# A change to a kernel

A Trainium2 kernel in raw Bass. Each change is traced through the code before it is run; then its result is given, and at the end why.

## The inputs

From the reference program:

~~~python
D_MODEL = 1024
BATCH = 1
SEQ = 512
DEPTH = 2
CHUNK = 64
Q_BLOCK = 128
N_HEADS = 8
QK_NOPE_DIM = 128
QK_ROPE_DIM = 64
V_HEAD_DIM = 128
Q_LORA_RANK = 512
KV_LORA_RANK = 256
ROPE_THETA = 10000.0
MAX_POS_OFFSET = 16384
CONV_WIDTH = 3
D_FF = ((8 * D_MODEL // 3 + 255) // 256) * 256
RMS_EPS = 1e-6
N_MLA_LAYERS = (DEPTH + 1) // 2
N_CONV_LAYERS = DEPTH // 2
MLA_IN_DIM = Q_LORA_RANK + KV_LORA_RANK + QK_ROPE_DIM
kernel_name = "hybrid_mla_shortconv_swiglu_trunk"
_drawn_inputs = setup_inputs
def setup_inputs(seed: int = 0) -> dict:
    key = jax.random.key(seed)
    ks = jax.random.split(key, 24)
    def w(k, shape, fan_in):
        return jax.random.normal(k, shape, jnp.float32) * (fan_in ** -0.5)
    def gain(k, shape):
        return 1.0 + 0.05 * jax.random.normal(k, shape, jnp.float32)
    x = jax.random.normal(ks[0], (BATCH, SEQ, D_MODEL), jnp.float32)
    offset = jax.random.randint(ks[1], (BATCH, 1), 0, MAX_POS_OFFSET, dtype=jnp.int32)
    positions = (offset + jnp.arange(SEQ, dtype=jnp.int32)[None, :]).astype(jnp.int32)
    L_a, L_b = N_MLA_LAYERS, N_CONV_LAYERS
    return {
        "x": x,
        "positions": positions,
        "mla_norm": gain(ks[2], (L_a, D_MODEL)),
        "mla_w_in": w(ks[3], (L_a, D_MODEL, MLA_IN_DIM), D_MODEL),
        "mla_g_cq": gain(ks[4], (L_a, Q_LORA_RANK)),
        "mla_g_ckv": gain(ks[5], (L_a, KV_LORA_RANK)),
        "mla_w_uq": w(ks[6], (L_a, Q_LORA_RANK, N_HEADS * (QK_NOPE_DIM + QK_ROPE_DIM)), Q_LORA_RANK),
        "mla_w_ukv": w(ks[7], (L_a, KV_LORA_RANK, N_HEADS * (QK_NOPE_DIM + V_HEAD_DIM)), KV_LORA_RANK),
        "mla_w_o": w(ks[8], (L_a, N_HEADS * V_HEAD_DIM, D_MODEL), N_HEADS * V_HEAD_DIM),
        "conv_norm": gain(ks[9], (L_b, D_MODEL)),
        "conv_w_in": w(ks[10], (L_b, D_MODEL, 3 * D_MODEL), D_MODEL),
        "conv_w": w(ks[11], (L_b, CONV_WIDTH, D_MODEL), CONV_WIDTH),
        "conv_w_out": w(ks[12], (L_b, D_MODEL, D_MODEL), D_MODEL),
        "ffn_norm": gain(ks[13], (DEPTH, D_MODEL)),
        "ffn_w_gate": w(ks[14], (DEPTH, D_MODEL, D_FF), D_MODEL),
        "ffn_w_up": w(ks[15], (DEPTH, D_MODEL, D_FF), D_MODEL),
        "ffn_w_down": w(ks[16], (DEPTH, D_FF, D_MODEL), D_FF),
        "final_norm": gain(ks[17], (D_MODEL,)),
    }
def setup_inputs(seed=0):
    import zlib
    import numpy as np
    out = dict(_drawn_inputs(seed))
    spreads = {}
    factors = {'mla_norm': 3.256,
     'mla_g_cq': 5.611,
     'mla_g_ckv': 3.639,
     'ffn_norm': 3.196,
     'conv_norm': 4.398}
    for name, (base, spread) in spreads.items():
        noise = np.random.default_rng([zlib.crc32(name.encode()), seed]).standard_normal(out[name].shape)
        drawn = base * np.exp(spread * noise) if base else spread * noise
        out[name] = __import__('jax').numpy.asarray(drawn.astype(out[name].dtype))
    for name, factor in factors.items():
        out[name] = (out[name] * factor).astype(out[name].dtype)
    return out
~~~

## The kernel

This version passes the check below. Parts that the changes do not touch are left out, as marked.

~~~python
from collections import Counter
from contextlib import ExitStack, contextmanager
import math
import numpy as np
import concourse.bass as bass
from concourse import mybir
F32 = mybir.dt.float32
F32R = mybir.dt.float32r
I32 = mybir.dt.int32
ALU = mybir.AluOpType
ACT = mybir.ActivationFunctionType
AX_X = mybir.AxisListType.X
ds = bass.ds
P = 128
SEQ = 512
TOK = SEQ // P
D = 1024
KD = D // P
HEADS, NOPE, ROPE, VDIM = 8, 128, 64, 128
QRANK, KVRANK = 512, 256
KQ, KKV = QRANK // P, KVRANK // P
# ... lines 22 to 26 left out
HALF = ROPE // 2
SLOT = KD * 2 * P
PAIRS = HEADS // 2
DOWN_K = [range(0, 8), range(8, 16), range(16, KF)]
UQ_N = KQ * 2 * (NOPE + ROPE)
# ... lines 32 to 34 left out
LAST_K = [range(0, 8), range(8, 14), range(14, KF)]
# ... lines 36 to 46 left out
QN, QR = 0, 2 * SEQ
# ... lines 48 to 50 left out
MASK_K = PT[0]
MID_TILES = -(-(PT[1] + TOK * PT_STEP) // SEQ)
# ... lines 53 to 57 left out
X_PAIR = X_FORMS * HT
# ... lines 59 to 67 left out
MID_AT = [i * MID_TILES * TILE_BYTES + PLACE for i in range(2)]
# ... lines 69 to 79 left out
FIRST_PIECES = [(int(k0 >= 5), (k0 - 5 * (k0 >= 5)) * FIRST_N, (k1 - 5 * (k0 >= 5)) * FIRST_N) for k0, k1 in FIRST_K]
X_BY_ACT = 2
WARM_UP = 13
MASKED = -float(2.0 ** 93)
Q_BANKS, K_BANKS, V_BANKS, TURNED, HEAD_BANKS = (4, 5, 6), (1, 2), (4, 5), ((7, 0, 1, 3), (7, 0, 6, 0)), (3, 7)
LATENT_BANKS, KEY_BANK, CQ_BANKS = (4, 5), 6, (1, 2, 0, 3)
W_O_BANKS, DOWN_BANKS, CONV_OUT_BANKS = ((4, 5), (2, 6)), ((4, 5), (6, 7)), ((0, 1), (2, 3))
# ... lines 87 to 92 left out
    for _ in range(2):
# ... lines 94 to 98 left out
class Tally:
    def __init__(self):
        self.base, self.here, self.per, self.i = Counter(), Counter(), {}, None
    def add(self, name, k=1):
        self.here[name] += k
        return self.now(name)
    def now(self, name):
        n = self.base[name] + self.here[name]
        per = self.per.get(name, 0)
        return n if self.i is None or not per else self.i * per + n
# ... lines 109 to 123 left out
def build(nc, x, head_in, positions, weights_in, out):
    with ExitStack() as ctx:
# ... lines 126 to 139 left out
        mid_hi, mid_lo = (placed(n, at, MID_TILES * SEQ) for n, at in zip(("mid_hi", "mid_lo"), MID_AT))
# ... lines 141 to 155 left out
        second = [placed(f"second{h}", SECOND_AT[h], SEQ) for h in range(2)]
# ... lines 157 to 165 left out
        ident, ones = sb("ident", P), sb("ones", P)
# ... lines 167 to 171 left out
        bank = [ctx.enter_context(nc.psum_tensor(f"bank{b}", [P, SEQ], F32)) for b in range(8)]
# ... lines 173 to 176 left out
        def tile(t, m, n=SEQ):
            return t[:, m * SEQ:m * SEQ + n]
        first_raw = placed("first_raw", MID_AT[0], KD * FIRST_N, F32)
        x_tokens = [work[:, j % 3 * D:(j % 3 + 1) * D] for j in range(TOK)]
        query_squares = [acc[:, :], sq[:, :], work[:, 3 * SEQ:4 * SEQ], work[:, 4 * SEQ:5 * SEQ]]
# ... lines 182 to 204 left out
        OWN, OTHER = ([[slice(half + g * HALF, half + (g + 1) * HALF) for half in (0, ROPE)] for g in order] for order in ((0, 1), (1, 0)))
# ... lines 206 to 222 left out
        chunk_done = [sem(f"chunk_done{s}") for s in range(2)]
        drained = [sem(f"drained{b}") for b in range(8)]
        operand_ready = sem("operand_ready")
        hi_taken = sem("hi_taken")
        squared = sem("squared")
        taps_started = sem("taps_started")
        query_squares_added = sem("query_squares_added")
# ... lines 230 to 240 left out
        masks_cleared, query_mask, key_mask = sem("masks_cleared"), sem("query_mask"), sem("key_mask")
# ... lines 242 to 244 left out
        rope_ready = sem("rope_ready")
# ... lines 246 to 248 left out
        first_query_done = sem("first_query_done")
# ... lines 250 to 273 left out
        def _(sp):
            T = Tally()
            def load(s, c, n=SLOT, unused=False):
                k = T.add(f"slot{s}")
# ... lines 278 to 281 left out
            def loads(c0, rounds, sizes):
                per = len(sizes)
                with T.loop(sp, rounds, slot0=per // 2, slot1=per // 2) as i:
                    for k, n in enumerate(sizes):
# ... lines 286 to 304 left out
            for c, n in [(4, UQ_N), (5, UKV_N)]:
                load(c % 2, c, n)
            c = loads(6, PAIRS - 1, [UQ_N, UKV_N])
# ... lines 308 to 313 left out
            for k, n in enumerate(LAST_N):
# ... lines 315 to 319 left out
            for half, ready in ((1, right_ready), (0, left_ready)):
                sp.wait_ge(ready, TOK)
                sp.dma_start(out[(TOK - 1) * P:, half * SEQ:(half + 1) * SEQ], y_half(TOK - 1, half)).then_inc(out_stored, 16)
            sp.wait_ge(out_stored, 16 * (TOK + 1))
        @block.gpsimd
        def _(pool):
# ... lines 326 to 332 left out
            do(pool.memset(ident[:, :], 0.0))
            pool.affine_select(out=ident[:, :], in_=ident[:, :], compare_op=ALU.not_equal, fill=1.0, base=0,
                               pattern=[[-1, P]], channel_multiplier=1).then_inc(ident_made, 1)
            def add_query_squares(m):
                pool.wait_ge(squared, m + 1)
                if m > 1:
                    pool.wait_ge(query_squares_added, m - 1)
                pool.tensor_tensor(acc[:, :], acc[:, :], query_squares[m], ALU.add).then_inc(query_squares_added, 1)
            add_query_squares(1)
            key, turned_key, part = tile(work, 0), tile(work, 1), tile(work, 2)
            pool.wait_ge(trig_done, 3)
            pool.wait_ge(drained[KEY_BANK], 1)
            do(pool.tensor_tensor(turned_key, key, cos[:, :], ALU.mult))
# ... lines 346 to 360 stand in the diff
            T = Tally()
            T.add("slot0", 3)
            T.add("slot1", 3)
            split(0, UQ_N)
            T.add("rope")
            with T.loop(pool, PAIRS - 1, slot0=1, slot1=1, rope=1):
                split(1, UKV_N)
                pool.wait_ge(rope_ready, T.add("rope"))
                split(0)
            split(1)
        @block.tensor
        def _(pe):
            T = Tally()
            def open_bank(b):
                wait(pe, drained[b], T.add(f"b{b}") - 1)
            def taken(b):
                pe.wait_ge(drained[b], T.now(f"b{b}"))
# ... lines 378 to 381 left out
            def slot(s, c0):
# ... lines 383 to 388 left out
            def chunk(s, banks, buf, ks=range(KD), first=True, last=True, ready=None, n0=0):
                pe.wait_ge(w_split[s], T.add(f"slot{s}"))
                if first:
                    for b in banks:
                        open_bank(b)
                k_tiles(s, banks, buf, ks, first, last, ready, n0).then_inc(chunk_done[s], 1)
            def k_tiles(s, banks, buf, ks, first, last, ready=None, n0=0):
                for n, k in enumerate(ks):
# ... lines 397 to 400 left out
                    for m, b in enumerate(banks):
                        mm = product(bank[b][:, :], slot(s, ((n0 + n) * len(banks) + m) * P), operand(buf, k),
                                     first and n == 0, last and n == len(ks) - 1)
                return mm
            def stat(b, tiles):
                if tiles:
                    pe.wait_ge(squares_added, T.add("added", tiles))
                open_bank(b)
                pe.matmul(bank[b][:, :], ones[:, :], acc[:, :], start=True, stop=True).then_inc(stat_summed, 1)
            def token_stat(b, squares):
                open_bank(b)
# ... lines 412 to 414 left out
            def spread(b, diagonals):
                open_bank(b)
# ... lines 417 to 421 left out
            for _ in range(WARM_UP):
# ... lines 423 to 426 left out
            for b in first_banks:
                open_bank(b)
            terms = [((w_hi[0], a_hi), (piece_hi, hi_taken)), ((w_lo[0], a_hi), (piece_split[0],)),
                     ((w_hi[0], a_lo), (operand_ready,))]
            for n, ((w_of, x_of), needed) in enumerate(terms):
                for semaphore in needed:
                    pe.wait_ge(semaphore, 1)
                for m, b in enumerate(first_banks):
                    pe.matmul(bank[b][:, :], w_of[:, m * P:(m + 1) * P], tile(x_of, 0), start=n == 0, stop=False, skip_group_check=True)
            for i, (k0, k1) in list(enumerate(FIRST_K))[1:]:
                s, c0, _ = FIRST_PIECES[i]
                pe.wait_ge(piece_split[i], 1)
                mm = k_tiles(s, first_banks, A, range(k0, k1), k0 == 0, k1 == KD, 0, n0=c0 // FIRST_N)
                if i >= 3:
                    mm.then_inc(chunk_done[s], 1)
            pe.wait_ge(w_split[0], T.add("slot0"))
            for b in CQ_BANKS[:2]:
                open_bank(b)
            k_tiles(0, CQ_BANKS[:2], A, range(2), True, False)
            pe.wait_ge(latent_added, 1)
            token_stat(7, acc)
            k_tiles(0, CQ_BANKS[:2], A, range(2, 6), False, False, n0=2)
            spread(7, sq)
            spread(0, acc)
            k_tiles(0, CQ_BANKS[:2], A, range(6, KD), False, True, n0=6).then_inc(chunk_done[0], 1)
            pe.wait_ge(w_split[1], T.add("slot1"))
            for b in CQ_BANKS[2:]:
                open_bank(b)
            k_tiles(1, CQ_BANKS[2:], A, range(KD // 2), True, False).then_inc(operands_half_read, 1)
            k_tiles(1, CQ_BANKS[2:], A, range(KD // 2, KD), False, True, n0=KD // 2).then_inc(chunk_done[1], 1)
            query_latents = [(b, T.now(f"b{b}")) for b in CQ_BANKS]
            made = KD
            def key(s, h):
                b = K_BANKS[h]
                open_bank(b)
                for k in range(KKV):
                    mm = product(bank[b][:, :], slot(s, (k * 4 + h) * P), operand(LATENT, k), k == 0, k == KKV - 1)
# ... lines 464 to 476 stand in the diff
                    mm.then_inc(first_query_done, 1)
                if m == 1:
                    mm.then_inc(chunk_done[s], 1)
            def values(s):
                for j in range(TOK):
                    b = V_BANKS[j // 2]
                    if j % 2 == 0:
                        open_bank(b)
                    for k in range(KKV):
                        c = tuple(t[:, k * SEQ + j * P:k * SEQ + (j + 1) * P] for t in LATENT)
                        wv = tuple(t[:, (k * 4 + 2) * P:(k * 4 + 4) * P] for t in (w_hi[s], w_lo[s]))
                        mm = product(bank[b][:, j % 2 * 2 * VDIM:(j % 2 + 1) * 2 * VDIM], c, wv, k == 0, k == KKV - 1)
                mm.then_inc(chunk_done[s], 1)
            def scores():
                queries = [T.now("b4") - 1, T.now("b5") - 1]
                keys = [T.now(f"b{b}") for b in K_BANKS]
                pe.wait_ge(rope_ready, T.add("rope"))
                pe.wait_ge(second_ready, T.add("second", 4))
                for h in range(2):
                    pe.wait_ge(drained[Q_BANKS[h]], queries[h])
                    pe.wait_ge(drained[K_BANKS[h]], keys[h])
                    for qi in range(TOK):
                        L = (qi + 1) * P
                        open_bank(qi)
                        o = bank[qi][:, 0:L]
                        qn = tuple(t[:, QN + h * SEQ + qi * P:QN + h * SEQ + (qi + 1) * P] for t in MID)
                        qr, second_qr = (t[:, qi * P:(qi + 1) * P] for t in (MID[h][:, QR:QR + SEQ], second[h]))
                        product(o, qn, tuple(t[:, KN + h * SEQ:KN + h * SEQ + L] for t in MID), True, False)
                        pe.matmul(o, qr, tile(a_hi, KQ + KKV, L), start=False, stop=False, skip_group_check=True)
                        pe.matmul(o, second_qr, tile(a_lo, KQ + KKV + h, L), start=False, stop=True,
                                  skip_group_check=True).then_inc(scores_done, 1)
            def turn(h, tiles):
                for qi in tiles:
                    pe.wait_ge(probs_ready, T.add("probs"))
                    b = TURNED[h][qi]
                    open_bank(b)
                    for j in range(qi + 1):
                        p0 = PROB[h][qi] + j * P
                        tr = pe.transpose(bank[b][:, j * P:(j + 1) * P], work[:, p0:p0 + P], ident[:, :])
                    tr.then_inc(probs_turned, 1)
                return [(TURNED[h][qi], T.now(f"b{TURNED[h][qi]}")) for qi in tiles]
            def heads(turned, values_taken):
                for b, n in values_taken:
                    pe.wait_ge(drained[b], n)
                for h, o in enumerate(HEAD_BANKS):
                    for b, n in turned[h]:
                        pe.wait_ge(drained[b], n)
                    open_bank(o)
                    for j in range(TOK):
                        v0, p0, n = VV + (j * 2 + h) * VDIM, PT[h] + j * SEQ, SEQ - j * P
                        mm = product(bank[o][:, j * P:], tuple(t[:, v0:v0 + VDIM] for t in MID),
# ... lines 528 to 544 stand in the diff
            with T.loop(pe, PAIRS - 1, slot0=1, slot1=1, rope=1, second=4, probs=8, **ROUND_USES):
                values_taken = [(b, T.now(f"b{b}")) for b in V_BANKS]
                scores()
                pe.wait_ge(w_split[0], T.add("slot0"))
                query(0, 2)
                query(0, 0)
                turned0 = turn(0, range(TOK))
                query(0, 1)
                turned1 = turn(1, (0, 1))
                pe.wait_ge(w_split[1], T.add("slot1"))
                key(1, 0)
                turned1 += turn(1, (2, 3))
                key(1, 1)
                heads((turned0, turned1), values_taken)
                values(1)
            values_taken = [(b, T.now(f"b{b}")) for b in V_BANKS]
            scores()
            def output(s, m, ks):
                b = W_O_BANKS[s][m]
                if ks[0] == 0:
                    open_bank(b)
                for k in ks:
                    mm = product(bank[b][:, :], slot(s, (k * 2 + m) * P), operand(HEAD_OUT, k), k == 0, k == HEADS - 1)
                return mm
            early, half = range(HEADS - 2), (HEADS - 2) // 2
# ... lines 570 to 575 left out
            output(1, 0, early[:half])
            turned1 = turn(1, (0, 1))
            output(1, 0, early[half:])
            turned1 += turn(1, (2, 3))
            heads((turned0, turned1), values_taken)
            output(1, 1, early[:half])
            for b in HEAD_BANKS:
                taken(b)
            last_two = range(HEADS - 2, HEADS)
            output(0, 0, last_two)
            output(0, 1, last_two).then_inc(chunk_done[0], 1)
            output(1, 1, early[half:])
            output(1, 0, last_two)
            output(1, 1, last_two).then_inc(chunk_done[1], 1)
# ... lines 590 to 601 left out
            def winograd(s, b0, x_of=x_block, sums_of=None):
# ... lines 603 to 610 left out
                pe.wait_ge(w_split[s], T.add(f"slot{s}"))
                for b in range(b0, b0 + 4):
                    open_bank(b)
# ... lines 614 to 623 left out
                block_product(p, blocks, 0, X_T3, False).then_inc(chunk_done[s], 1)
            def last_tiles(s, banks, ks, ready=None):
                pe.wait_ge(w_split[s], T.add(f"slot{s}"))
                for m, b in enumerate(banks):
# ... lines 628 to 631 left out
                    mm.then_inc((tile_summed, chunk_done[s])[m], 1)
            def whole(s, b, n, k):
                return product(bank[b][:, :], slot(s, n * 2 * P), operand(INNER, k), k == 0, False)
            def half(s, h, n, k):
                return product(bank[HALF_BANKS[h]][:, 0:HT], slot(s, (n * 2 + 1) * P),
                               tuple(half_of(t, h) for t in operand(INNER, k)), k == 0, False)
            def last_pair(s, b, ks, ends):
                pe.wait_ge(w_split[s], T.add(f"slot{s}"))
# ... lines 640 to 652 left out
                mm.then_inc(chunk_done[s], 1)
            def ffn(made, last=False):
# ... lines 655 to 662 left out
                def down_chunk(c):
                    banks, ks = DOWN_BANKS[c // 3], DOWN_K[c % 3]
                    if c % 3 < 2:
                        chunk(c % 2, banks, INNER, ks, c % 3 == 0, False, ready=made if c < 3 else None)
                    else:
                        pe.wait_ge(w_split[c % 2], T.add(f"slot{c % 2}"))
                        for m, b in enumerate(banks):
# ... lines 670 to 673 left out
                            mm.then_inc((tile_summed, chunk_done[c % 2])[m], 1)
# ... lines 675 to 704 left out
            for s, ks in ((0, range(6)), (1, range(2))):
                pe.wait_ge(w_split[s], T.add(f"slot{s}"))
# ... lines 707 to 709 left out
            k_tiles(0, CONV_OUT_BANKS[0], CONV_IN, range(6, KD), False, True, ready=made, n0=6).then_inc(chunk_done[0], 1)
            k_tiles(1, CONV_OUT_BANKS[1], CONV_IN, range(2, KD), False, True, n0=2).then_inc(chunk_done[1], 1)
# ... lines 712 to 750 left out
        def _(act):
            T = Tally()
            def split(s, n=SLOT):
                k = T.add(f"slot{s}")
                act.wait_ge(raw_loaded[s], (k - 1) * 16)
                act.wait_ge(chunk_done[s], k - 1)
                act.activation(w_hi[s][:, 0:n], raw[s][:, 0:n], ACT.Copy).then_inc(hi_split[s], 1)
# ... lines 758 to 760 left out
            def token_rms_of(b, width):
                act.wait_ge(stat_summed, T.add("stat"))
                act.activation(token_rms[:, :], bank[b][:, 0:TOK], ACT.Sqrt, bias=eps[:, 0:1], scale=1.0 / width).then_inc(drained[b], 1)
            def take(dst, src, scale=1.0):
                act.activation(dst, src, ACT.Copy, scale=scale).then_inc(hi_taken, 1)
            def square(src, dst, ring):
                if ring:
                    wait(act, squares_added, max(0, T.add("added") - ring))
                act.activation(dst, src, ACT.Square).then_inc(squared, 1)
# ... lines 770 to 772 left out
            def take_x(ms):
                for m in ms:
                    for i, (m0, _) in enumerate(FIRST_K):
                        if m == m0:
                            act.wait_ge(x_loaded[i], 16)
                    take(tile(a_hi, m), tile(xT, m), gain("mla_norm", m))
# ... lines 779 to 787 left out
            for i, ks in enumerate(FIRST_K):
                first_split(i)
                take_x(range(*ks))
# ... lines 791 to 798 left out
            act.wait_ge(chunk_done[1], 1)
# ... lines 800 to 804 left out
            act.wait_ge(drained[7], T.add("b7"))
# ... lines 806 to 808 left out
            act.activation(sq[:, :], bank[7][:, :], ACT.Copy).then_inc(drained[7], 1)
            act.wait_ge(rms_spread, 2)
            act.activation(rstd[:, :], bank[0][:, :], ACT.Copy).then_inc(drained[0], 1)
# ... lines 812 to 816 left out
            idle_sqrt()
            for t, b in enumerate(LATENT_BANKS):
                act.wait_ge(drained[b], T.add(f"b{b}"))
                take(tile(LATENT[0], t), tile(work, KQ + t))
            split(0, UQ_N)
            for m in range(2):
                square(bank[CQ_BANKS[m]][:, :], query_squares[m], 0)
            def query_latents(ms):
                for m in ms:
                    take(tile(a_hi, m), bank[CQ_BANKS[m]][:, :], gain("mla_g_cq", m))
            act.wait_ge(operands_half_read, 1)
# ... lines 828 to 833 stand in the diff
            act.wait_ge(key_rest, 1)
# ... lines 835 to 855 stand in the diff
                    take(tile(mid_hi[:, VV:], h), bank[b][:, :])
            def exps(h):
                for qi in range(TOK):
                    act.wait_ge(max_ready, T.add("max"))
                    k, L = h * TOK + qi, (qi + 1) * P
                    act.activation(work[:, PROB[h][qi]:PROB[h][qi] + L], bank[qi][:, 0:L], ACT.Exp, bias=exp_bias[:, k:k + 1],
                                   scale=query_scale[:, qi:qi + 1], accum_out=row_sum[:, k:k + 1]).then_inc(drained[qi], 1)
            def normalised(h):
                for qi in range(TOK):
                    act.wait_ge(inverse_ready, T.add("inverse"))
                    k, pr = h * TOK + qi, work[:, PROB[h][qi]:PROB[h][qi] + (qi + 1) * P]
                    act.activation(pr, pr, ACT.Copy, scale=row_inv[:, k:k + 1]).then_inc(probs_ready, 1)
            def turned(h, tiles):
                for qi in tiles:
                    act.wait_ge(probs_turned, T.add("turned"))
                    take(turned_view(mid_hi, h, qi), turned_bank(h, qi))
            def rotary_queries():
                act.wait_ge(rotated, T.add("rotated"))
                for h in range(2):
                    take(tile(MID[h][:, QR:], 0), tile(work, 5))
            def second_queries():
# ... lines 877 to 893 stand in the diff
                normalised(0)
                split(1, UKV_N)
                exps(1)
                normalised(1)
                turned(0, range(TOK))
                turned(1, (0, 1))
                queries(0)
                turned(1, (2, 3))
                keys()
                rotary_queries()
                split(0)
                second_queries()
                values(1)
# ... lines 907 to 915 left out
            def conv_scaled(k):
                if k > 1:
                    act.wait_ge(x_split, T.now("x") + k - 1)
# ... lines 919 to 924 left out
            def conv_operands(c):
                ks = {9: (0, 1), 10: (2,), 11: (3,)}.get(c, ())
                for k in ks:
                    conv_scaled(k)
                for k in ks:
                    conv_tail_hi(k)
            def residuals(banks, per, sizes, norm=None, also=None):
                chunks = KD // 2 * per
                for c in range(chunks):
# ... lines 934 to 938 left out
                    if c % per == per - 1:
                        for h, b in enumerate(banks[pair % len(banks)]):
                            act.wait_ge(result_added, T.add("result"))
                            T.add(f"b{b}")
                            square(tile(xT, 2 * pair + h), tile(work, 4 + h), 2)
                    if also:
                        also(c)
            def x_operands(k, banks, norm, split_next):
                buf, half = x_form[k % 2], X_PAIR // 2
                def part_hi(n):
                    cols = slice(k * X_PAIR + n * half, k * X_PAIR + (n + 1) * half)
                    act.activation(x_hi[:, cols], buf[:, n * half:(n + 1) * half], ACT.Copy).then_inc(x_hi_made, 1)
                if k < K_PAIRS - 1:
                    split_next()
                if k > 1:
                    act.wait_ge(x_split, T.now("x") + 2 * (k - 1))
                for h, b in enumerate(banks):
                    act.wait_ge(drained[b], T.add(f"b{b}"))
# ... lines 957 to 959 left out
                for h in range(2):
                    square(tile(xT, 2 * k + h), tile(work, 4 + h), 2)
# ... lines 962 to 970 left out
            def blocks_hi(s):
                k = T.add(f"slot{s}")
                act.wait_ge(formed[s], T.add(f"formed{s}"))
                act.wait_ge(chunk_done[s], k - 1)
# ... lines 975 to 981 left out
            def copy_last(g, s):
                b = (GATE_BANK, UP_BANK)[g]
                act.wait_ge(drained[b + 2], T.add(f"b{b + 2}"))
                act.wait_ge(chunk_done[s], T.now(f"slot{s}"))
                act.activation(copies[g][0], bank[b][:, 0:HT], ACT.Copy).then_inc(drained[b], 1)
# ... lines 987 to 1024 left out
            def down_copies_of(s):
                for n in (1, 5, 6):
                    down_copy(n)
                act.wait_ge(chunk_done[s], T.now(f"slot{s}"))
                act.activation(down_copies["last"], bank[0][:, 0:HT], ACT.Copy).then_inc(drained[0], 1)
# ... lines 1030 to 1054 left out
            def ffn(layer):
# ... lines 1056 to 1059 left out
                act.wait_ge(drained[1], T.add("b1"))
# ... lines 1061 to 1093 left out
            act.activation(rstd[:, :], bank[6][:, :], ACT.Sqrt, bias=eps[:, 0:1], scale=1.0 / D).then_inc(drained[6], 1)
# ... lines 1095 to 1122 left out
            def half_rms(h):
                act.wait_ge(stat_summed, T.add("stat"))
                act.activation(token_rms[:, 2 * h:2 * h + 2], bank[6][:, 2 * h:2 * h + 2], ACT.Sqrt, bias=eps[:, 0:1],
                               scale=1.0 / D).then_inc(drained[6], 1)
# ... lines 1127 to 1139 left out
        def _(v):
# ... lines 1141 to 1144 left out
            def settle():
                v.wait_ge(step, T.now("step"))
            def drain(b, instruction):
                instruction.then_inc(drained[b], 1)
                T.add(f"b{b}")
# ... lines 1150 to 1152 left out
            def all_ready():
                v.wait_ge(operand_ready, T.now("operand"))
            def landed(*banks):
                for b in banks:
                    v.wait_ge(drained[b], T.now(f"b{b}"))
            def done(s):
                v.wait_ge(chunk_done[s], T.now(f"slot{s}"))
            def split(s, n=SLOT):
                v.wait_ge(hi_split[s], T.add(f"slot{s}") - 1)
                v.tensor_tensor(w_lo[s][:, 0:n], raw[s][:, 0:n], w_hi[s][:, 0:n], ALU.subtract).then_inc(w_split[s], 1)
# ... lines 1163 to 1171 left out
            def clear_acc():
                wait(v, squares_added, T.now("added"))
                do(v.memset(acc[:, :], 0.0))
                settle()
            def add_squares(buffers):
                for buf in buffers:
                    wait(v, squares_added, T.now("added"))
# ... lines 1179 to 1181 left out
            def inverse_rms(b):
                v.wait_ge(rms_done, T.add("rms"))
                drain(b, v.reciprocal(rstd[:, :], bank[b][:, :]))
                landed(b)
            def scaled(m, b):
                drain(b, v.tensor_tensor(tile(work, m), bank[b][:, :], rstd[:, :], ALU.mult))
            def taken():
                v.wait_ge(hi_taken, T.add("taken"))
            def lo(dst, src, hi):
                return v.tensor_tensor(dst, src, hi, ALU.subtract)
            def rotate(dst, tmp, src, b=None):
                do(v.tensor_tensor(dst, src, cos[:, :], ALU.mult))
                for to, of in SWAPPED:
                    part = v.tensor_tensor(tmp[to, :], src[of, :], sin[of, :], ALU.mult)
                    if to.start and b is not None:
                        drain(b, part)
# ... lines 1198 to 1203 left out
            def diagonals(dst, scale):
                for j in range(TOK):
                    v.tensor_scalar(dst[:, j * P:(j + 1) * P], ident[:, :], scale[:, j:j + 1], None, ALU.mult).then_inc(token_scales, 1)
# ... lines 1207 to 1211 left out
            mask_k = mid_lo[:, MASK_K:MASK_K + SEQ]
            for t in (*second, mask_k):
                v.memset(t[:, :].bitcast(F32), 0.0).then_inc(masks_cleared, 1)
# ... lines 1215 to 1217 left out
            def x_rest(ms):
                for m in ms:
                    taken()
                    ready(v.scalar_tensor_tensor(tile(a_lo, m), tile(xT, m), gain("mla_norm", m), tile(a_hi, m).bitcast(F32),
                                                 ALU.mult, ALU.subtract))
            for i, ks in enumerate(FIRST_K):
                first_split(i)
                x_rest(range(*ks))
# ... lines 1226 to 1228 left out
            def less_turns(unit):
                do(v.tensor_scalar(turns, angle, 1.0 / (2 * math.pi * unit), ROUND, ALU.mult, ALU.add))
# ... lines 1231 to 1233 left out
                for part in two_pi_parts():
                    do(v.scalar_tensor_tensor(angle, turns, -part * unit, angle, ALU.mult, ALU.add))
# ... lines 1236 to 1239 left out
            do(v.tensor_scalar(angle, angle, vec[:, FREQ:FREQ + 1], None, ALU.mult))
# ... lines 1241 to 1247 left out
            small(v.tensor_tensor(x_scale2[:, :], x_scale[:, :], x_scale[:, :], ALU.mult))
            v.wait_ge(stat_summed, 1)
            drain(7, v.tensor_tensor(latent_sum[:, :], bank[7][:, 0:TOK], x_scale2[:, :], ALU.mult))
            v.wait_ge(rms_done, T.add("rms"))
            small(v.reciprocal(latent_scale[:, :], latent_rms[:, :]))
            small(v.tensor_tensor(latent_scale[:, :], latent_scale[:, :], x_scale[:, :], ALU.mult))
            v.wait_ge(ident_made, 1)
            diagonals(sq, latent_scale)
            diagonals(acc, x_scale)
            split(1)
            less_turns(1.0)
            v.tensor_scalar(angle, angle, PI_BELOW, -PI_BELOW, ALU.min, ALU.max).then_inc(angles_ready, 1)
            v.wait_ge(drained[7], T.add("b7"))
            for t, b in enumerate(LATENT_BANKS):
                drain(b, v.scalar_tensor_tensor(tile(work, KQ + t), bank[b][:, :], gain("mla_g_ckv", t), sq[:, :], ALU.mult, ALU.mult))
            v.wait_ge(drained[0], T.add("b0"))
            scaled(0, KEY_BANK)
            for t in range(KKV):
# ... lines 1266 to 1272 stand in the diff
            T.add("squared", KQ)
            def keys():
# ... lines 1275 to 1291 stand in the diff
                for h in range(2):
                    for half in (0, ROPE):
                        own_dims, other = (slice(half + g * HALF, half + (g + 1) * HALF) for g in (h, 1 - h))
                        ins = v.tensor_copy(tile(MID[h][:, QR:], 0)[other, :], rest[own_dims, :])
                ins.then_inc(rope_ready, 1)
            def values():
                for h, b in enumerate(V_BANKS):
                    taken()
                    drain(b, lo(tile(mid_lo[:, VV:], h), bank[b][:, :], tile(mid_hi[:, VV:], h)))
            def row_maxima(h):
                for qi in range(TOK):
                    k, L = h * TOK + qi, (qi + 1) * P
# ... lines 1304 to 1306 left out
                    v.tensor_scalar(exp_bias[:, k:k + 1], row_max[:, k:k + 1], query_scale[:, qi:qi + 1], -1.0,
                                    ALU.mult, ALU.mult).then_inc(max_ready, 1)
            def inverse_sums(h):
                for qi in range(TOK):
                    k = h * TOK + qi
                    v.wait_ge(drained[qi], T.add(f"b{qi}"))
                    v.reciprocal(row_inv[:, k:k + 1], row_sum[:, k:k + 1]).then_inc(inverse_ready, 1)
            def turned(h, tiles):
                for qi in tiles:
                    taken()
                    drain(TURNED[h][qi], lo(turned_view(mid_lo, h, qi), turned_bank(h, qi), turned_view(mid_hi, h, qi)))
            def heads(o):
                for h, b in enumerate(HEAD_BANKS):
                    v.wait_ge(head_done, T.add("heads"))
                    do(v.tensor_copy(HEAD_OUT[0][:, ds(o + h * SEQ, SEQ)], bank[b][:, :]))
                settle()
                for h, b in enumerate(HEAD_BANKS):
                    hi_t, lo_t = (t[:, ds(o + h * SEQ, SEQ)] for t in HEAD_OUT)
                    drain(b, lo(lo_t, bank[b][:, :], hi_t))
# ... lines 1326 to 1353 stand in the diff
                inverse_sums(0)
                row_maxima(1)
                inverse_sums(1)
                turned(0, range(TOK))
                v.wait_ge(rope_ready, T.now("rope"))
                rotate_queries()
                turned(1, (0, 1))
                queries()
                turned(1, (2, 3))
                keys()
                rotary_queries()
                T.add("slot0")
                T.add("slot1")
                heads(i * (2 * SEQ))
                values()
# ... lines 1369 to 1376 left out
            def add_result(b, m):
                drain(b, v.tensor_tensor(at(xT, m), bank[b][:, :], at(xT, m), ALU.add))
            def add_scaled(b, m):
                t = tile(work, b % 2)
                drain(b, v.tensor_tensor(t, bank[b][:, :], rstd[:, :], ALU.mult))
# ... lines 1382 to 1384 left out
            def added():
                v.wait_ge(result_added, T.now("result"))
# ... lines 1387 to 1413 left out
            def x_rest_of(k, n):
                half = X_PAIR // 2
                cols, own = slice(k * X_PAIR + n * half, k * X_PAIR + (n + 1) * half), slice(n * half, (n + 1) * half)
                v.wait_ge(x_hi_made, T.add("x"))
                v.tensor_tensor(x_lo[:, cols], x_form[k % 2][:, own], x_hi[:, cols], ALU.subtract).then_inc(x_split, 1)
            def mixer_out(all_banks):
                for c in range(K_PAIRS):
                    banks = all_banks[c % 2]
                    done(c % 2)
                    for h, b in enumerate(banks):
# ... lines 1424 to 1432 left out
            def forms(s):
# ... lines 1434 to 1436 left out
                v.wait_ge(raw_loaded[s], T.now(f"slot{s}") * 16)
                wait(v, sums_split[1 - s], T.now(f"sums{1 - s}"))
# ... lines 1439 to 1444 left out
            def forms_split(s, sums_of=None):
                v.wait_ge(hi_split[s], T.add(f"slot{s}") - 1)
# ... lines 1447 to 1450 left out
            def plain_round():
# ... lines 1452 to 1459 left out
                for b in range(2):
                    v.wait_ge(silu_done, T.add("silu"))
                    drain(2 + b, v.tensor_tensor(tile(inner, b), bank[2 + b][:, :], tile(work, 3 + b), ALU.mult))
                landed(2, 3)
            def gate_times_rms(m, banks):
                landed(*banks)
                t = tile(work, 3 + m)
                v.tensor_tensor(t, t, rstd[:, :], ALU.mult).then_inc(gate_scaled, 1)
            def top_left(g, dst):
# ... lines 1469 to 1471 left out
                drain(b, v.tensor_tensor(dst(0, 0), bank[b][:, 0:HT], copies[g][0], ALU.add))
            def top_right(g, dst):
# ... lines 1474 to 1476 left out
                drain(b, v.tensor_tensor(dst(0, 1), bank[b][:, 0:HT], copies[g][2], ALU.add))
            def bottom(g, dst):
                done(g)
                b = (GATE_BANK, UP_BANK)[g]
                v.wait_ge(drained[b], T.add(f"b{b}"))
                do(v.tensor_tensor(dst(1, 1), copies[g][0], copies[g][1], ALU.add))
                drain(b + 3, v.tensor_tensor(dst(1, 0), bank[b + 3][:, 0:HT], copies[g][0], ALU.add))
            def inner_product(f, m, banks):
# ... lines 1485 to 1487 left out
                v.tensor_tensor(t, t, tile(work, 3 + m), ALU.mult).then_inc(inner_ready, 1)
# ... lines 1489 to 1543 left out
            def down_corners(s):
                v.wait_ge(product_copied, T.add("copied"))
                v.wait_ge(product_done[2], T.add("p2"))
                drain(2, v.tensor_tensor(half_of(top, 0), bank[2][:, 0:HT], half_of(top, 0), ALU.add))
                v.wait_ge(product_copied, T.add("copied", 2))
                v.wait_ge(product_done[3], T.add("p3"))
                drain(1, v.tensor_tensor(half_of(top, 1), bank[1][:, 0:HT], half_of(top, 1), ALU.add))
                done(s)
                v.wait_ge(drained[0], T.add("b0"))
                do(v.tensor_tensor(half_of(bottom_, 1), half_of(bottom_, 0), half_of(bottom_, 1), ALU.add))
                settle()
                drain(3, v.tensor_tensor(half_of(bottom_, 0), bank[3][:, 0:HT], half_of(bottom_, 0), ALU.add))
# ... lines 1556 to 1569 left out
            def pair_sums(banks, ms, s, final):
                for b, m in zip(banks, ms):
# ... lines 1572 to 1576 left out
                    v.wait_ge(squares_added, T.now("added"))
                    drain(b, v.tensor_tensor(t, bank[b][:, :], rstd[:, :], ALU.mult))
                    landed(b)
                    add_to_x(t, m, final)
            def ffn(name):
# ... lines 1582 to 1597 left out
                def weigh(ms):
                    for m in ms:
                        v.tensor_scalar(final_x(m), tile(xT, m), gain("final_norm", m), None, ALU.mult).then_inc(weighted, 1)
# ... lines 1601 to 1620 left out
                def last_down():
# ... lines 1622 to 1633 left out
                    v.wait_ge(sums_split[1], T.now("sums1"))
# ... lines 1635 to 1650 left out
                    v.wait_ge(w_split[0], T.now("slot0"))
                    v.wait_ge(sums_split[0], T.now("sums0"))
                    weigh(range(KD // 2))
                    split(1, LAST_N[1])
                    v.wait_ge(w_split[1], T.now("slot1"))
# ... lines 1656 to 1674 left out
            def corners(s):
                done(s)
                b = GATE_BANK
                v.wait_ge(drained[b], T.add(f"b{b}"))
                drain(b + 3, v.tensor_tensor(u_half(1, 0), bank[b + 3][:, 0:HT], copies[0][0], ALU.add))
                v.tensor_tensor(u_half(1, 1), copies[0][0], copies[0][1], ALU.add).then_inc(part_summed, 1)
                v.wait_ge(part_summed, T.add("parts"))
                for b in range(2):
                    v.tensor_tensor(mix_u[b], mix_u[b], mix_y[b], ALU.mult).then_inc(u_made, 1)
# ... lines 1684 to 1697 left out
            def drained_part(tiles, b0, scale):
                for b in range(2):
                    drain(b0 + b, v.tensor_tensor(tiles[b], bank[b0 + b][:, :], scale, ALU.mult))
# ... lines 1701 to 1705 left out
            v.wait_ge(drained[6], T.add("b6"))
# ... lines 1707 to 1732 left out
            def half_result(h):
# ... lines 1734 to 1739 left out
                drain(b, v.tensor_tensor(t, bank[b][:, 0:HT], half_of(rstd, h), ALU.mult))
# ... lines 1741 to 1743 left out
            def half_weighed(h):
                added()
                v.tensor_scalar(half_of(final_x(KD - 1), h), half_of(tile(xT, KD - 1), h), gain("final_norm", KD - 1), None,
                                ALU.mult).then_inc(weighted, 1)
            def token_scale(h):
                v.wait_ge(drained[6], T.add("b6"))
                v.reciprocal(query_scale[:, 2 * h:2 * h + 2], token_rms[:, 2 * h:2 * h + 2]).then_inc(token_scaled, 1)
            def left(j):
                v.wait_ge(token_scaled, j // 2 + 1)
                v.wait_ge(left_turned, j + 1)
                v.tensor_scalar(y_half(j, 0), bank[LEFT_BANKS[j]][:, :], query_scale[:, j:j + 1], None, ALU.mult).then_inc(left_ready, 1)
# ... lines 1755 to 1769 left out
def weight_stream(w):
# ... lines 1771 to 1781 left out
    queries = [pair(uq, h, ((0, NOPE), (NOPE, HALF), (NOPE + HALF, HALF))) for h in range(0, HEADS, 2)]
    latents = [pair(ukv, h, ((0, NOPE), (NOPE, VDIM))) for h in range(0, HEADS, 2)]
# ... lines 1784 to 1787 left out
    for layer in range(2):
# ... lines 1789 to 1799 left out
        for m in range(KD // 2):
            for i in LAST_ORDER[m] if layer else range(3):
                ks = (LAST_K if layer else DOWN_K)[i]
                chunk = columns(w["ffn_w_down"][layer][ks[0] * P:(ks[-1] + 1) * P], span(m * 2 * P))
                yield block_order(chunk) if layer and m and i == 2 else chunk
def kernel(**inputs):
# ... lines 1806 to 1812 left out
    rows = [w["mla_norm"], w["mla_g_cq"], w["mla_g_ckv"], w["ffn_norm"][0:1], w["conv_norm"], w["ffn_norm"][1:2],
# ... lines 1814 to 1831 left out
~~~

## The check

Each version is built for the chip and then run in the instruction-level simulator with its race detector on. The run must end, and the outputs must be finite and agree with the reference within bounds. A version can fail by a data race, a semaphore race, a deadlock, NaN or inf, wrong values, a read of memory that it has not written, or a refusal by the build. The simulator fills memory that was never written with NaN and refuses most reads of bytes that still belong to an earlier tile.

## Change 1, to the kernel above

~~~diff
--- before.py
+++ after.py
@@ -346,15 +346,15 @@
             for to, of in SWAPPED:
                 do(pool.tensor_tensor(part[to, :], key[of, :], sin[of, :], ALU.mult))
             pool.tensor_tensor(turned_key, turned_key, part, ALU.add).then_inc(key_rotated, 1)
+            for m in range(2, KQ):
+                add_query_squares(m)
+            pool.wait_ge(query_squares_added, KQ - 1)
             pool.wait_ge(key_mask, 2)
             for h in range(2):
                 pool.wait_ge(key_ready, h + 1)
                 rows = OTHER[h][0]
                 pool.tensor_copy(tile(a_lo, KQ + KKV + h)[rows, :], mid_lo[rows, MASK_K:MASK_K + SEQ]).then_inc(key_masked, 1)
                 pool.wait_ge(key_masked, h + 1)
-            pool.wait_ge(rope_ready, 1)
-            for m in range(2, KQ):
-                add_query_squares(m)
             def split(s, n=SLOT):
                 pool.wait_ge(hi_split[s], T.add(f"slot{s}") - 1)
                 pool.tensor_tensor(w_lo[s][:, 0:n], raw[s][:, 0:n], w_hi[s][:, 0:n], ALU.subtract).then_inc(w_split[s], 1)
@@ -464,13 +464,16 @@
                 if h == 1:
                     mm.then_inc(keys_done, 1)
                 return mm
-            def query(s, m, latents=None):
+            def query(s, m, latents=None, ks=range(KQ)):
                 b = Q_BANKS[m]
-                open_bank(b)
-                for k in range(KQ):
+                if ks[0] == 0:
+                    open_bank(b)
+                for k in ks:
                     if latents is not None:
                         pe.wait_ge(drained[latents[k][0]], latents[k][1])
                     mm = product(bank[b][:, :], slot(s, (k * 3 + m) * P), operand(A, k), k == 0, k == KQ - 1)
+                if ks[-1] < KQ - 1:
+                    return
                 if m == 2:
                     mm.then_inc(rotary_done, 1)
                 if m == 0:
@@ -528,17 +531,18 @@
                                      tuple(t[:, p0:p0 + n] for t in MID), j == 0, j == TOK - 1)
                     mm.then_inc(head_done, 1)
             pe.wait_ge(w_split[0], T.add("slot0"))
-            query(0, 2, query_latents)
-            query(0, 0)
+            for ks in (range(KQ // 2), range(KQ // 2, KQ)):
+                query(0, 2, query_latents, ks)
+                query(0, 0, None, ks)
             query(0, 1)
             pe.wait_ge(w_split[1], T.add("slot1"))
             pe.wait_ge(operand_ready, made + KKV)
             made += KKV
             key(1, 0)
             key(1, 1)
-            values(1)
             pe.wait_ge(query_squares_added, KQ - 1)
             token_stat(7, acc)
+            values(1)
             pe.wait_ge(key_ready, 2)
             pe.wait_ge(key_masked, 2)
             pe.wait_ge(ident_made, 1)
@@ -828,6 +832,9 @@
             query_latents(range(2))
             act.wait_ge(chunk_done[1], T.now("slot1"))
             query_latents(range(2, KQ))
+            for m, n in ((2, 2), (3, 1)):
+                act.wait_ge(drained[CQ_BANKS[m]], n)
+                square(bank[CQ_BANKS[m]][:, :], query_squares[m], 0)
             act.wait_ge(key_rotated, 1)
             take(tile(a_hi, KQ + KKV), tile(work, 1))
             split(1, UKV_N)
@@ -835,21 +842,20 @@
             for h in range(2):
                 act.activation(tile(a_lo, KQ + KKV + h), tile(work, 2), ACT.Copy,
                                scale=vec[:, HEAD_MASK + h:HEAD_MASK + h + 1]).then_inc(key_ready, 1)
-            for m, n in ((2, 2), (3, 1)):
-                act.wait_ge(drained[CQ_BANKS[m]], n)
-                square(bank[CQ_BANKS[m]][:, :], query_squares[m], 0)
             banks_used(dict(b0=2, b1=1, b2=1, b3=1, b6=1, b7=1))
             def keys():
                 act.wait_ge(keys_done, T.add("keys"))
                 for h, b in enumerate(K_BANKS):
                     take(tile(mid_hi[:, KN:], h), bank[b][:, :])
+            def query_of(s, h):
+                if h == 0:
+                    act.wait_ge(first_query_done, T.add("query"))
+                else:
+                    act.wait_ge(chunk_done[s], T.now(f"slot{s}"))
+                take(tile(mid_hi[:, QN:], h), bank[Q_BANKS[h]][:, :])
             def queries(s):
                 for h in range(2):
-                    if h == 0:
-                        act.wait_ge(first_query_done, T.add("query"))
-                    else:
-                        act.wait_ge(chunk_done[s], T.now(f"slot{s}"))
-                    take(tile(mid_hi[:, QN:], h), bank[Q_BANKS[h]][:, :])
+                    query_of(s, h)
             def values(s):
                 act.wait_ge(chunk_done[s], T.now(f"slot{s}"))
                 for h, b in enumerate(V_BANKS):
@@ -877,17 +883,18 @@
                 for h in range(2):
                     for rows in OWN[h]:
                         act.activation(second[h][rows, :], tile(work, 5)[rows, :], ACT.Copy).then_inc(second_ready, 1)
+            query_of(0, 0)
             rotary_queries()
-            queries(0)
+            query_of(0, 1)
             act.wait_ge(query_mask, 2)
             second_queries()
             keys()
-            split(0, UQ_N)
-            values(1)
             act.wait_ge(drained[7], T.add("b7"))
             act.activation(token_rms[:, :], query_sum[:, :], ACT.Sqrt, bias=eps[:, 0:1], scale=1.0 / QRANK).then_inc(rms_done, 1)
             T.add("stat", 2)
             act.activation(act_scratch[:, :], eps[:, :], ACT.Exp)
+            split(0, UQ_N)
+            values(1)
             banks_used(dict(b1=1, b2=1, b4=2, b5=2, b6=1))
             with T.loop(act, PAIRS - 1, slot0=1, slot1=1, keys=1, query=1, max=8, inverse=8, turned=8, rotated=1, **ROUND_USES):
                 exps(0)
@@ -1266,7 +1273,18 @@
                 taken()
                 ready(lo(tile(LATENT[1], t), tile(work, KQ + t), tile(LATENT[0], t)))
             split(0, UQ_N)
+            def masks():
+                v.wait_ge(masks_cleared, 3)
+                for h in range(2):
+                    rows = OTHER[h][0]
+                    own_rows = ident[rows, rows.start:rows.start + TOK].rearrange("p (c o) -> p c o", o=1).to_broadcast([HALF, TOK, ROPE])
+                    queries_of, keys_of = (t[rows, :].rearrange("p (c n) -> p c n", n=P)[:, :, half * ROPE:(half + 1) * ROPE]
+                                           for half, t in enumerate((second[h], mask_k)))
+                    v.tensor_scalar(queries_of, own_rows, 1.0, None, ALU.mult).then_inc(query_mask, 1)
+                    v.tensor_scalar(keys_of, own_rows, MASKED, None, ALU.mult).then_inc(key_mask, 1)
             for m, b in enumerate(CQ_BANKS):
+                if m == 2:
+                    masks()
                 taken()
                 drain(b, v.scalar_tensor_tensor(tile(a_lo, m), bank[b][:, :], gain("mla_g_cq", m), tile(a_hi, m).bitcast(F32),
                                                 ALU.mult, ALU.subtract))
@@ -1275,17 +1293,21 @@
                 for h, b in enumerate(K_BANKS):
                     taken()
                     drain(b, lo(tile(mid_lo[:, KN:], h), bank[b][:, :], tile(mid_hi[:, KN:], h)))
+            def query_rest(h):
+                b = Q_BANKS[h]
+                drain(b, lo(tile(mid_lo[:, QN:], h), bank[b][:, :], tile(mid_hi[:, QN:], h)))
             def queries():
                 for h in range(2):
-                    b = Q_BANKS[h]
                     taken()
-                    drain(b, lo(tile(mid_lo[:, QN:], h), bank[b][:, :], tile(mid_hi[:, QN:], h)))
+                    query_rest(h)
             def rotate_queries():
                 v.wait_ge(rotary_done, T.add("rope"))
                 rotate(tile(work, 5), sq[:, :], bank[Q_BANKS[2]][:, :], b=Q_BANKS[2])
             def rotary_queries():
                 taken()
                 taken()
+                rotary_rest()
+            def rotary_rest():
                 rest = sq[:, :]
                 do(lo(rest, tile(work, 5), tile(mid_hi[:, QR:], 0)))
                 settle()
@@ -1326,28 +1348,24 @@
             def key_take():
                 taken()
                 lo(tile(work, 2), tile(work, 1), tile(a_hi, KQ + KKV)).then_inc(key_rest, 1)
-            v.wait_ge(masks_cleared, 3)
-            for h in range(2):
-                rows = OTHER[h][0]
-                own_rows = ident[rows, rows.start:rows.start + TOK].rearrange("p (c o) -> p c o", o=1).to_broadcast([HALF, TOK, ROPE])
-                queries_of, keys_of = (t[rows, :].rearrange("p (c n) -> p c n", n=P)[:, :, half * ROPE:(half + 1) * ROPE]
-                                       for half, t in enumerate((second[h], mask_k)))
-                v.tensor_scalar(queries_of, own_rows, 1.0, None, ALU.mult).then_inc(query_mask, 1)
-                v.tensor_scalar(keys_of, own_rows, MASKED, None, ALU.mult).then_inc(key_mask, 1)
             key_take()
             v.wait_ge(trig_done, 3)
             v.wait_ge(query_squares_added, 1)
             rotate_queries()
             split(1, UKV_N)
-            rotary_queries()
-            queries()
-            keys()
+            taken()
+            query_rest(0)
+            for _ in range(3):
+                taken()
+            query_rest(1)
+            rotary_rest()
             v.wait_ge(stat_summed, 2)
             drain(7, v.tensor_tensor(query_sum[:, :], bank[7][:, 0:TOK], x_scale2[:, :], ALU.mult))
-            values()
+            keys()
             v.wait_ge(rms_done, T.add("rms"))
             small(v.reciprocal(query_scale[:, :], token_rms[:, :]))
             small(v.scalar_tensor_tensor(query_scale[:, :], query_scale[:, :], SCALE, x_scale[:, :], ALU.mult, ALU.mult))
+            values()
             T.add("slot0")
             with T.loop(v, PAIRS - 1, slot0=1, slot1=1, taken=16, step=13, scores=8, heads=2, rope=1, rotated=1, **ROUND_USES) as i:
                 row_maxima(0)
~~~

### Trace

1. Hunks in order.
- GpSimd: `add_query_squares(2)`, `(3)` move ahead of `pool.wait_ge(key_mask, 2)`; `pool.wait_ge(rope_ready, 1)` is removed; `pool.wait_ge(query_squares_added, KQ - 1)` is added. Touches `acc`, `query_squares[2..3]`.
- PE `query`: gains `ks`; opens the bank only at k=0; returns before the increments unless k=3 is reached.
- PE prologue: queries 2 and 0 interleave in halves of k (banks 6, 4); `token_stat(7, acc)` moves before `values(1)`.
- ACT: the squares of banks 0 and 3 move before the `key_rotated` wait.
- ACT: `query_of` split out of `queries`.
- ACT prologue: takes in order query 0, rotary twice, query 1, keys; the Sqrt and Exp move before `split(0, UQ_N)` and `values(1)`.
- DVE: `masks()` moves into the CQ loop at m=2.
- DVE: `query_rest`, `rotary_rest` split out.
- DVE prologue: reordered; `drain(7, ...)` before `keys()`, `values()` after `query_scale`.

2. Early squares into `work` tiles 3 and 4. `query_squares[2]` is `work[:, 1536:2048]`, `[3]` is `work[:, 2048:2560]`, that is tile 4 = `tile(work, KQ + 0)`. Is the latent in tile 4 overwritten before DVE reads it? DVE reads it in `lo(tile(LATENT[1], t), tile(work, KQ + t), ...)`, then later runs the CQ loop, whose drains raise `drained[0]` to 2 (ACT's `rstd` copy gave 1) and `drained[3]` to 1. The square for m=3 waits `drained[3] >= 1`, an increment of a later DVE instruction; the Trainium skill, PSUM page, gives the DVE queue as strict FIFO. These waits also keep ACT off banks 0 and 3 until DVE's read is done. GpSimd's key work uses tiles 0, 1, 2 only. Closed by `act.wait_ge(drained[CQ_BANKS[m]], n)`.

3. Do banks 0 and 3 get reopened under the squares? `open_bank(0)` in `scores()` follows `second_ready` 4, raised by ACT after the squares, and PE has waited `query_squares_added` 3, which needs `squared` 4. Safe on both counts.

4. The removed `pool.wait_ge(rope_ready, 1)`. What did it guard? Adds 2 and 3 write `acc` and read tiles 3 and 4; `sq` is read only by add 1, and DVE waits `query_squares_added` 1 before `rotate_queries` writes `sq`. Add m waits `squared` m+1 and `query_squares_added` m-1: m=2 needs 3 and 1, m=3 needs 4 and 2. In the loop GpSimd's `T.add("rope")` outside gives 1, so trips wait 2, 3, 4. The value 1 is now skipped by GpSimd, and the producer of the value 2 sits many handshakes later. No data depends on the removed wait in the printed lines.

5. Deadlock through GpSimd? Order: `key_rotated`, add 2, add 3, `key_mask` 2, `key_ready`. The squares need `drained[0]` 2 and `drained[3]` 1 from DVE, which need ACT's `query_latents` takes, issued earlier. `masks()` waits only `masks_cleared` 3 from DVE's own memsets, and `ident_made` was waited before `diagonals`. `key_rotated` comes before adds 2 and 3 and needs `trig_done` 3, `drained[6]` 1 and, through add 1, `squared` 2; the first two are not behind a query square in the printed lines, and ACT issues squares 0 and 1 before `query_latents`. No cycle.

6. `masks()` earlier: it writes `second[h]` rows `OTHER[h][0]` and `mask_k`, all cleared by the three memsets it waits for. Is `mask_k` overwritten or aliased in between? `MASK_K = PT[0]` lies in `mid_lo`, next written by `turned` in the loop. `first_raw` aliases `MID_AT[0]`, `mid_hi`, not `mid_lo`. `SECOND_AT` is left out; the bytes were already written as `second` at the start.

7. Interleaved groups on PE. Sequence: bank 6 k=0,1; bank 4 k=0,1; bank 6 k=2,3; bank 4 k=2,3. The Trainium skill, PSUM page, says the first matmul of a group clears bits of its own bank only, so bank 4's start leaves bank 6's sum intact. `query(0, 0, None, ks)` reads `operand(A, k)` for k that `query(0, 2, ...)` just waited on through `drained[latents[k][0]]`. Each bank is opened once, as before, so the tallies are unchanged. `rotary_done` and `first_query_done` fire once each, at k=3. `open_bank(4)` waits `drained[4]` 1, given by DVE's latent drain. The body of `product` is left out.

8. `hi_taken` order. After the key take ACT issues: query 0 (n+1), rotary (n+2, n+3), query 1 (n+4), keys (n+5, n+6), values (n+7, n+8). DVE waits n+1 then `query_rest(0)`; n+2..n+4 then `query_rest(1)` and `rotary_rest()`; `keys()` n+5, n+6; `values()` n+7, n+8. The total of 8 equals the old total. ACT's `rotary_queries` waits `rotated`, raised in `rotate_queries` before DVE's first `taken()`. DVE `split(1, UKV_N)` needs ACT's `split(1, UKV_N)`, issued before `query_of(0, 0)`. The pairs match.

9. Bank 7 and the keys. DVE now waits `stat_summed` 2 before `keys()`. PE issues `key(1, 0)`, `key(1, 1)`, then `token_stat(7, acc)`. `key` opens banks 1 and 2 on their CQ drains, not on DVE's `keys()`. `token_stat` opens bank 7 for its third use, waiting `drained[7]` 2 (DVE's `latent_sum` drain, ACT's `sq` copy). PE needed `w_split[1]` from DVE's earlier split. DVE's drain makes `drained[7]` 3. ACT's wait: `T.add("b7")` gave 1 at line 805, `banks_used(b7=1)` 2, now 3; met after ACT's `keys()`, which needs only `keys_done`. DVE `keys()` then needs takes already issued. `rms_done` comes before ACT's `values(1)`, so DVE's wait on it before `values()` is met.

10. `values(1)` on PE opens banks 4 and 5 for their third use, waiting for 2: `query_rest(0)` and `query_rest(1)` give these before the `stat_summed` wait. ACT `split(0, UQ_N)` waits `chunk_done[0]` at the value `query_of(0, 1)` already waited. `query_of(0, 1)` reads `T.now("slot0")` before that split's `T.add`, as before, and `values(1)` reads `slot1`, unaffected.

11. PSUM conflicts between ACT and DVE. ACT reads bank 4 while DVE's `rotate` reads bank 6: different banks. ACT reads banks 1, 2 while DVE reads 5 and 7. DVE's read of each bank follows the `taken()` for it. ACT's `second_queries` reads tile 5 while `rotary_rest` reads it too: reads only. `rotary_rest` writes `MID[h]` QR rows after waiting n+4, which covers both rotary takes.

12. `query_scale` is written before DVE's `values()` and is read by ACT's `exps` after `max_ready`, raised later on DVE. `query_sum` keeps its order through `drained[7]`.

13. Forecast. No certain fault was found. The riskiest new access is the m=3 square into `work` tile 4, closed by `act.wait_ge(drained[CQ_BANKS[m]], n)` with n=1; next is the interleaving of banks 6 and 4, closed by the per-bank clear. A residual risk is a race on left-out aliases (`second`, other users of `work` tiles 3 and 4) or on the dropped `rope_ready` wait. The version is expected to pass.

Verdict before the run: it passes the check (chance of passing: 77 in 100).

### Result

The version passed the check. It also gave the right result on a Trainium2 chip.

## Why change 1 passed

A near version failed with a data race:

~~~text
PsumBankConflict: PSUM bank conflict (core 0): DVE READ(bank0) and the earlier Activation READ(bank0) both use PSUM bank 0, partitions 0-31, and nothing orders them: the earlier instruction is Activation instruction #42 and engine DVE is only synchronized with Activation instructions through #40.
Prior Instruction I-4216 : ACT Activation wait:S[drained1]>=1 out=[dt.float32@work_set+1536:[[3072, 128], [1, 512]]] in=[dt.float32@bank0_set:[[512, 128], [1, 512]], 0, 1, 0] func=ActivationFunctionType.Square  update:S[squared]++1
[cut]
~~~

From that version to this one:

~~~diff
--- before.py
+++ after.py
@@ -349,4 +349,5 @@
             for m in range(2, KQ):
                 add_query_squares(m)
+            pool.wait_ge(query_squares_added, KQ - 1)
             pool.wait_ge(key_mask, 2)
             for h in range(2):
@@ -832,6 +833,6 @@
             act.wait_ge(chunk_done[1], T.now("slot1"))
             query_latents(range(2, KQ))
-            act.wait_ge(drained[CQ_BANKS[0]], 1)
-            for m in range(2, KQ):
+            for m, n in ((2, 2), (3, 1)):
+                act.wait_ge(drained[CQ_BANKS[m]], n)
                 square(bank[CQ_BANKS[m]][:, :], query_squares[m], 0)
             act.wait_ge(key_rotated, 1)
~~~

The weakest place is the pair of ACT squares moved up behind `query_latents(range(2, KQ))`. With `CQ_BANKS` = (1, 2, 0, 3), they read banks 0 and 3. DVE reads the same banks in its CQ loop after only `taken()`, which covers ACT's take and no later ACT read.

The rule comes from the Trainium skill's PSUM page, and the message agrees with it. Two engines on one bank and quadrant must be ordered, reads against reads included; where the accesses overlap in time, the chip raises a collision and readers can get wrong data.

The line that keeps it right is `act.wait_ge(drained[CQ_BANKS[m]], n)` with `((2, 2), (3, 1))`. Bank 0 needs 2 because ACT's `rstd` copy gave the first increment and DVE's drain gives the second. Bank 3 needs 1, from DVE's drain.

The near version waited once, on `drained[CQ_BANKS[0]]`, which is bank 1. I-4216 shows `wait:S[drained1]>=1`, reads `bank0` and writes `work_set+1536`, which is `query_squares[2]`. That wait covers DVE's m=0 drain only. The DVE instruction is cut from the message; it is likely the m=2 `scalar_tensor_tensor` on bank 0. The near version on a chip: not run.

The trace in hindsight. Step 2 decided it: it counted `drained[0]` to 2 and `drained[3]` to 1 and noted that these waits keep ACT off both banks. Step 13 named the right line but ranked the `work` tile 4 overwrite first; the near run failed on bank 0.

Step 11 is false in "DVE's read of each bank follows the `taken()` for it": bank 6 follows `rotary_done` and bank 7 follows `stat_summed` 2.

Steps 4, 6, 7, 8 and 9 rested on left-out lines (`T.loop`, `turned_view`, `FIRST_N`, `product`, the `rotated` increment, `banks_used`). The run settles step 13's doubts for the check: no race was reported on `second`, on `work` tiles 3 and 4, or from the dropped `rope_ready` wait.

To carry over. When a second read of a PSUM bank is moved next to another engine's read of it, check, through the index table, which semaphore the wait names, and that the wait covers the other engine's read, as where the count includes that engine's increment on that read or on a later compute instruction. Reads by two engines collide too.
